# A change to a kernel

A Trainium2 kernel in Tile. Each change is traced through the code before it is run; then its result is given, and at the end why.

## The inputs

From the reference program:

~~~python
D_MODEL = 1024
BATCH = 1
SEQ = 256
DEPTH = 2
D_MIX = D_MODEL
SB_WIDTH = D_MIX // 2
CONV_WIDTH = D_MIX - SB_WIDTH
SB_HEAD_DIM = 64
SB_HEADS = SB_WIDTH // SB_HEAD_DIM
CONV_K = 3
Q_BLOCK = 128
D_FF = 7 * D_MODEL // 2
N_EXPERTS = 8
TOP_K = 2
D_PLE = 256
N_DENSE = (DEPTH + 1) // 2
N_MOE = DEPTH // 2
D_IN_PROJ = 3 * SB_WIDTH + 3 * CONV_WIDTH
EPS = 1e-6
kernel_name = "hybrid_stickbreak_shortconv_moe_ple"
_drawn_inputs = setup_inputs
def setup_inputs(seed: int = 0) -> dict:
    key = jax.random.key(seed)
    ks = jax.random.split(key, 24)
    def nrm(k, shape, scale):
        return jax.random.normal(k, shape, jnp.float32) * scale
    def gain(k, shape):
        return 1.0 + 0.02 * jax.random.normal(k, shape, jnp.float32)
    return {
        "x": nrm(ks[0], (BATCH, SEQ, D_MODEL), 1.0),
        "p": nrm(ks[1], (DEPTH, BATCH, SEQ, D_PLE), 1.0),
        "mix_norm_g": gain(ks[2], (DEPTH, D_MODEL)),
        "w_in": nrm(ks[3], (DEPTH, D_MODEL, D_IN_PROJ), D_MODEL ** -0.5),
        "q_norm_g": gain(ks[4], (DEPTH, SB_HEAD_DIM)),
        "k_norm_g": gain(ks[5], (DEPTH, SB_HEAD_DIM)),
        "conv_w": nrm(ks[6], (DEPTH, CONV_K, CONV_WIDTH), CONV_K ** -0.5),
        "conv_b": nrm(ks[7], (DEPTH, CONV_WIDTH), 0.02),
        "attn_out_g": gain(ks[8], (DEPTH, SB_WIDTH)),
        "conv_out_g": gain(ks[9], (DEPTH, CONV_WIDTH)),
        "w_o": nrm(ks[10], (DEPTH, D_MIX, D_MODEL), D_MIX ** -0.5),
        "ffn_norm_g": gain(ks[11], (DEPTH, D_MODEL)),
        "dense_w1": nrm(ks[12], (N_DENSE, D_MODEL, D_FF), D_MODEL ** -0.5),
        "dense_w3": nrm(ks[13], (N_DENSE, D_MODEL, D_FF), D_MODEL ** -0.5),
        "dense_w2": nrm(ks[14], (N_DENSE, D_FF, D_MODEL), D_FF ** -0.5),
        "router_w": nrm(ks[15], (N_MOE, D_MODEL, N_EXPERTS), D_MODEL ** -0.5),
        "moe_w1": nrm(ks[16], (N_MOE, N_EXPERTS, D_MODEL, D_FF), D_MODEL ** -0.5),
        "moe_w3": nrm(ks[17], (N_MOE, N_EXPERTS, D_MODEL, D_FF), D_MODEL ** -0.5),
        "moe_w2": nrm(ks[18], (N_MOE, N_EXPERTS, D_FF, D_MODEL), D_FF ** -0.5),
        "ple_norm_g": gain(ks[19], (DEPTH, D_MODEL)),
        "ple_gate_w": nrm(ks[20], (DEPTH, D_MODEL, D_MODEL), D_MODEL ** -0.5),
        "ple_proj_w": nrm(ks[21], (DEPTH, D_PLE, D_MODEL), D_PLE ** -0.5),
    }
def setup_inputs(seed=0):
    import zlib
    import numpy as np
    out = dict(_drawn_inputs(seed))
    spreads = {}
    factors = {'q_norm_g': 3.925,
     'k_norm_g': 7.594,
     'attn_out_g': 2.98,
     'conv_out_g': 2.71,
     'ple_norm_g': 29.512,
     'ffn_norm_g': 3.111}
    for name, (base, spread) in spreads.items():
        noise = np.random.default_rng([zlib.crc32(name.encode()), seed]).standard_normal(out[name].shape)
        drawn = base * np.exp(spread * noise) if base else spread * noise
        out[name] = __import__('jax').numpy.asarray(drawn.astype(out[name].dtype))
    for name, factor in factors.items():
        out[name] = (out[name] * factor).astype(out[name].dtype)
    return out
~~~

## The kernel

This version passes the check below. Parts that the changes do not touch are left out, as marked.

~~~python
from contextlib import ExitStack
import concourse.bass as bass
import concourse.tile as tile
from concourse import mybir
from concourse._compat import with_exitstack
F32 = mybir.dt.float32
BF16 = mybir.dt.bfloat16
F32R = mybir.dt.float32r
I32 = mybir.dt.int32
AF = mybir.ActivationFunctionType
ALU = mybir.AluOpType
AX = mybir.AxisListType
PSUM = bass.MemoryType.PSUM
P = 128
D = 1024
S = 256
NT = S // P
KD = D // P
NE = 8
NH = 8
DH = 64
NB = 7
PART = 1024
NPART = 5
LOADS = 13
EMB = 2
SPB = 2
EPS = 1e-6
G_MIX, G_FFN, G_PLE = 0, 16, 32
G_ATT, G_CONV = 48, 56
C_W, C_B = 64, 88
G_Q, G_K = 96, 98
ROUTER = 100
NPAR = 164
C_ID, C_LT, C_IOTA, C_E = 0, 128, 256, 384
NCONST = 448
@with_exitstack
def trunk(ctx: ExitStack, tc: tile.TileContext, a, out):
    nc = tc.nc
    pool = lambda name, bufs=1, **k: ctx.enter_context(tc.tile_pool(name=name, bufs=bufs, **k))
    const = pool("const")
    state = pool("state")
    rawp = pool("rawp", 14)
    wp = pool("wp", NPART)
    xp = pool("xp", 1)
    small = pool("small", 2)
    junkp = pool("junkp", 1)
    acc = pool("acc", 4, space=PSUM)
    mm = pool("mm", 2, space=PSUM)
    tp = pool("tp", 2, space=PSUM)
    tc.keep_in_program_order(nc.scalar.preload_act_table_set("natural_log_exp_and_others"))
    par = const.tile([P, NPAR], F32, name="par")
    nc.sync.dma_start(par, a["par"])
    cst = const.tile([P, NCONST], F32, name="cst")
# ... lines 55 to 58 left out
    mhalf = const.tile([P, 8], F32, name="mhalf")
    nc.vector.memset(mhalf, -0.5)
    gtr = const.tile([P, P], F32R, name="gtr")
    onesr = const.tile([P, P], F32R, name="onesr")
    one1 = const.tile([P, 1], F32, name="one1")
    nc.vector.memset(one1, 1.0)
    gqk = const.tile([P, 2], F32, name="gqk")
    nc.vector.scalar_tensor_tensor(gqk, par[:, G_Q:G_Q + 2], 0.125, par[:, G_K:G_K + 2],
                                   op0=ALU.mult, op1=ALU.mult)
    h = [state.tile([P, D], F32, name=f"h{t}") for t in range(NT)]
    def load(src, w=2048, n=1):
        raw = rawp.tile([P, w], F32, tag="raw", name="raw")
        for i in range(n):
            cs = slice(i * w // n, (i + 1) * w // n)
            nc.sync.dma_start(raw[:, cs], src[:, cs])
        return raw
    def split(raw, w=PART, pieces=1, eng=nc.vector):
        wh = wp.tile([P, w], F32R, tag="wh", name="wh")
        wl = wp.tile([P, w], F32R, tag="wl", name="wl")
        n = w // pieces
        for i in range(pieces):
            cs = slice(i * n, (i + 1) * n)
            nc.scalar.copy(wh[:, cs], raw[:, cs])
            eng.tensor_sub(wl[:, cs], raw[:, cs], wh[:, cs].bitcast(F32))
        return wh, wl
    def emb(l):
        return [(a["pT"][l].rearrange("p k s -> p (k s)"), S), (a["w_p"][l], D)]
    plan = []
    for l in range(2):
# ... lines 88 to 98 left out
    for i, x in enumerate(plan):
        if isinstance(x, list):
            flat += x[:4] + late
            late = x[4:]
            if i + 1 == len(plan) or not isinstance(plan[i + 1], list):
                flat += late
                late = []
        else:
            flat.append(x)
    plan = flat
    parts = [(x, c) for x in plan for c in range(-(-x[0].shape[-1] // PART))]
    ready = []
    raws = {}
    used = [0]
    pieces = [2]
    ahead = [NPART]
    def loads(upto):
        for i in range(len(ready), min(upto, len(parts))):
            (src, n), c = parts[i]
            if i not in raws:
                w = src.shape[-1]
                raw = load(src, w, 2 if i < 4 else 1)
                for j in range(-(-w // PART)):
                    raws[i + j] = raw[:, j * PART:min(w, (j + 1) * PART)]
    def prepare(upto, eng=nc.vector):
        loads(upto)
        while len(ready) < min(upto, len(parts)):
            i = len(ready)
            n = parts[i][0][1]
            raw = raws.pop(i)
            ready.append([x.rearrange("p (k n) -> p k n", n=n) for x in split(raw, raw.shape[-1], pieces[0], eng)])
    def weights(src=None, n=None, once=False, keep=0):
        if src is not None:
            width = src.shape[-1]
            raw = load(src, width)
            pw = min(width, PART)
            p = [[x.rearrange("p (k n) -> p k n", n=n) for x in split(raw[:, c:c + pw], pw)]
                 for c in range(0, width, pw)]
        else:
            (src, n), _ = parts[used[0]]
            i0, m = used[0], -(-src.shape[-1] // PART)
            used[0] += m
# ... lines 141 to 145 left out
        def at(k):
            c = k // kp
            if once and c not in seen:
                seen.add(c)
                if c:
                    prepare(i0 + c + ahead[0])
            return [x[:, k % kp, :] for x in p[c]]
        return at
    def mm3(ps, lh, ll, rh, rl, start, stop):
        nc.tensor.matmul(ps, ll, rh, start=start, stop=False)
        nc.tensor.matmul(ps, lh, rl, start=False, stop=False)
        nc.tensor.matmul(ps, lh, rh, start=False, stop=stop)
    def rstd(dst, ss, n):
        ms = small.tile(list(ss.shape), F32, tag="ms", name="ms")
        nc.vector.tensor_scalar(ms, ss, 1.0 / n, EPS, op0=ALU.mult, op1=ALU.add)
        nc.gpsimd.tensor_tensor(dst, ms, mhalf[:, 0:ss.shape[-1]], op=ALU.pow)
    class TokenRstd:
        def __init__(self, src=None):
            self.src = src or h
            self.ss = small.tile([P, 2, NT], F32, tag="ss", name="ss")
            self.r = None
        def part(self, n):
            for t in range(NT):
                junk = junkp.tile([P, 512], BF16, tag="junk", name="junk")
                nc.scalar.activation(junk, self.src[t][:, n * 512:(n + 1) * 512], AF.Square,
                                     accum_out=self.ss[:, n, t:t + 1])
        def done(self):
            nc.vector.tensor_add(self.ss[:, 0, :], self.ss[:, 0, :], self.ss[:, 1, :])
            self.r = small.tile([P, NT], F32, tag="r", name="r")
            rstd(self.r, self.ss[:, 0, :], D)
    def scaled_split(dh, dl, src, g):
        nc.scalar.activation(dh, src, AF.Identity, scale=g)
        nc.vector.scalar_tensor_tensor(dl, src, g, dh.bitcast(F32), op0=ALU.mult, op1=ALU.subtract)
    def x_tiles(raw=False):
        return [rawp.tile([P, KD, S], F32R, tag="raw", name=n) if raw else xp.tile([P, KD, S], F32R, tag=n, name=n)
                for n in ("xh", "xl")]
    class Transposed:
        def __init__(self, g0, other=(mm, "mm"), raw=False, src=None):
            self.g0, self.other, self.src = g0, other, src or h
            self.h, self.l = x_tiles(raw)
            self.rs = TokenRstd(self.src)
        def step(self, k):
            pts = []
            for kk, (pl, tag) in enumerate(((tp, "t"), self.other)):
                pts.append(pl.tile([P, 512], F32, tag=tag, name="pt"))
                for t in range(NT):
                    nc.tensor.transpose(pts[kk][:, t * P:(t + 1) * P],
                                        self.src[t][:, (k + kk) * P:(k + kk + 1) * P], ident)
            for kk in range(2):
                scaled_split(self.h[:, k + kk, :], self.l[:, k + kk, :], pts[kk][:, 0:S],
                             par[:, self.g0 + k + kk:self.g0 + k + kk + 1])
        def rest(self):
            self.step(4)
            self.step(6)
            if ahead[0] < NPART:
                ahead[0] = NPART
                prepare(used[0] - 2 + NPART)
            self.rs.part(0)
            self.rs.part(1)
            self.rs.done()
    def run(chunks, between=()):
        between = dict(between)
        for i, c in enumerate(chunks):
            c()
            for f in between.get(i, ()):
                f()
    def gemm_tokens(xh, xl, k0s, pss, done, srcs=None, first=False, final=False):
        chunks = []
        held = {}
        def chunk(i, t, ks=range(4)):
            if t == 0 and 0 in ks:
                held[i] = weights(*((srcs[i], 512) if srcs is not None else ()))
            if i == 0 and t == 0 and 0 in ks:
                held["ps"] = pss()
            ts = slice(t * P, (t + 1) * P)
            for k in ks:
                kk = k0s[i] + k
                mm3(held["ps"][t], xh[:, kk, ts], xl[:, kk, ts], *held[i](k),
                    start=(i == 0 and k == 0), stop=(i == len(k0s) - 1 and k == 3))
            if i == len(k0s) - 1 and 3 in ks:
                done(t, held["ps"][t])
        def halves(i, t):
            if i == 0:
                held["c"] = [held["ps"][t], *pss(1)]
            for c in range(2):
                cs = slice(c * S, (c + 1) * S)
                ps = held["c"][c][:, 0:S]
                for k in range(4):
                    kk = k0s[i] + k
                    mm3(ps, xh[:, kk, t * P:(t + 1) * P], xl[:, kk, t * P:(t + 1) * P], *[x[:, cs] for x in held[i](k)],
                        start=(i == 0 and k == 0), stop=(i == len(k0s) - 1 and k == 3))
                if i == len(k0s) - 1:
                    done(t, [ps, ps], (c,))
        def both(i):
            for k in range(4):
                for t in range(NT):
                    chunk(i, t, (k,))
        for i in range(len(k0s)):
            if i == 0 and first:
                chunks += [lambda: both(0), lambda: None]
                continue
            for t in range(NT):
                f = halves if final and t == NT - 1 else chunk
                chunks.append(lambda i=i, t=t, f=f: f(i, t))
        return chunks
    def banks(name, pl=acc, tag="acc"):
        return lambda n=NT: [pl.tile([P, 512], F32, tag=tag, name=name) for _ in range(n)]
    def mixer(l, xt, after):
        with tc.tile_pool(name="att", bufs=2) as ap, tc.tile_pool(name="att1", bufs=1) as a1:
            if l == 0:
                xh, xl = x_tiles()
                rs = TokenRstd()
                xsq = rawp.tile([P, KD, S], F32, tag="raw", name="xsq")
                raw = rawp.tile([P, 4, 512], F32, tag="raw", name="raw")
                xr = rawp.tile([P, KD, S], F32, tag="raw", name="xr")
                ready.extend([wp.tile([P, 2, 512], F32R, tag=n, name=n) for n in ("wh", "wl")] for _ in range(2))
# ... lines 262 to 266 left out
                for k in range(KD):
                    scaled_split(xh[:, k, :], xl[:, k, :], xr[:, k, :], par[:, G_MIX + k:G_MIX + k + 1])
                    if k < 4:
                        wh, wl = [x[:, k % 2, :] for x in ready[k // 2]]
                        nc.scalar.copy(wh, raw[:, k, :])
                        nc.vector.tensor_sub(wl, raw[:, k, :], wh.bitcast(F32))
                    nc.gpsimd.tensor_mul(xsq[:, k, :], xr[:, k, :], xr[:, k, :])
# ... lines 274 to 278 left out
            qk = rawp.tile([P, 2, 4, S], F32, tag="raw", name="qk")
            qT, kT = qk[:, 0], qk[:, 1]
            vg = {}
            def v_g():
                if not vg:
                    t = rawp.tile([P, 2, 1024], F32, tag="raw", name="vg")
                    vg["v"] = t[:, 0].rearrange("p (t d) -> p t d", t=NT)
                    vg["g"] = t[:, 1].rearrange("p (c s) -> p c s", c=4)
                return vg["v"], vg["g"]
            qn = rawp.tile([P, 2 * NT, 512], F32, tag="raw", name="qn")
            def tokens_in():
                pq = tp.tile([P, 512], F32, tag="t", name="pq")
                for t in range(NT):
                    nc.tensor.matmul(pq[:, t:t + 1], xsq[:, 0, t * P:(t + 1) * P], one1, start=True, stop=True)
                rs.r = small.tile([P, NT], F32, tag="r", name="r")
                rstd(rs.r, pq[:, 0:NT], D)
                nc.sync.dma_start(cst, a["cst"])
            def consts():
                gt = rawp.tile([P, P], F32, tag="raw", name="gt")
                nc.sync.dma_start(gt, a["gt"])
                nc.gpsimd.tensor_copy(gtr, gt)
                nc.gpsimd.tensor_copy(onesr, one1.broadcast_to([P, P]))
            def load_h():
                for t in range(NT):
                    nc.sync.dma_start(h[t], a["x"][t])
            def qkv_done(j):
                def done(t, ps):
# ... lines 306 to 311 left out
                    s8 = small.tile([P, NH], F32, tag="s8", name="s8")
                    nc.vector.reduce_sum(s8, n.rearrange("p (a d) -> p a d", d=DH), axis=AX.X)
                    r8 = small.tile([P, NH], F32, tag="r8", name="r8")
# ... lines 315 to 320 left out
            def head_T(j, t):
                def go():
                    pt = tp.tile([P, 512], F32, tag="t", name="pt")
                    n = qn[:, j * NT + t, :]
                    for c in range(4):
                        nc.tensor.transpose(pt[:, c * P:(c + 1) * P], n[:, c * P:(c + 1) * P], ident)
                    pv = pt.rearrange("p (c q) -> p c q", q=P)
                    if j == 0:
                        nc.vector.tensor_copy(qT[:, :, t * P:(t + 1) * P], pv)
                    else:
                        nc.scalar.activation(kT[:, :, t * P:(t + 1) * P], pv, AF.Identity, scale=gqk[:, l:l + 1])
                return go
            rbc = a1.tile([P, S], F32, tag="rbc", name="rbc")
            r2bc = a1.tile([P, S], F32, tag="r2bc", name="r2bc")
            def spread():
                rb = a1.tile([P, NT, P], F32, tag="bs", name="rb")
                prb = tp.tile([P, 512], F32, tag="t", name="prb")
                for t in range(NT):
                    nc.vector.tensor_scalar(rb[:, t, :], onesr.bitcast(F32), rs.r[:, t:t + 1], None, op0=ALU.mult)
                    nc.tensor.matmul(prb[:, t * P:(t + 1) * P], rb[:, t, :], ident, start=True, stop=True)
                nc.scalar.copy(rbc, prb[:, 0:S])
                nc.scalar.activation(r2bc, prb[:, 0:S], AF.Square)
            mh, ml = x_tiles(True)
            sqs = [a1.tile([P, S], F32, tag=f"sqs{i}", name="sqs") for i in range(2)]
            def mixed(i, k, src):
                gcol = (G_ATT, G_CONV)[i] + l * 4 + k
                scaled_split(mh[:, i * 4 + k, :], ml[:, i * 4 + k, :], src, par[:, gcol:gcol + 1])
                if k == 0:
                    nc.scalar.activation(sqs[i], src, AF.Square)
                else:
                    sq = ap.tile([P, S], F32, tag="sqk", name="sqk", bufs=1)
                    nc.scalar.activation(sq, src, AF.Square)
                    nc.gpsimd.tensor_add(sqs[i], sqs[i], sq)
            mask = lt.rearrange("p (o q) -> p o q", o=1).broadcast_to([P, 2, P])
            hd = {}
            def scores(i):
                hp, hs = i // 2, slice(i % 2 * DH, (i % 2 + 1) * DH)
                z = acc.tile([P, 512], F32, tag="acc", name="z")
                nc.tensor.matmul(z[:, 0:S], kT[hs, hp, 0:P], qT[hs, hp, :], start=True, stop=True)
                nc.tensor.matmul(z[:, S:S + P], kT[hs, hp, P:S], qT[hs, hp, P:S], start=True, stop=True)
                zz = z[:, 0:384]
                tt = ap.tile([P, 384], F32, tag="tt", name="tt", bufs=6)
# ... lines 363 to 365 left out
                sp = ap.tile([P, 3, P], F32, tag="sp", name="sp", bufs=SPB)
# ... lines 367 to 369 left out
                sph = ap.tile([P, 3, P], F32R, tag="sph", name="sph")
                nc.scalar.copy(sph, sp)
                spl = ap.tile([P, 3, P], F32R, tag="spl", name="spl")
                nc.gpsimd.tensor_sub(spl, sp, sph.bitcast(F32))
                nc.vector.scalar_tensor_tensor(tt, zz, 0.0, tt, op0=ALU.min, op1=ALU.subtract)
                hd[i] = (sph, spl, tt)
            def weigh(i):
                sph, spl, lb = hd[i]
                later = acc.tile([P, 512], F32, tag="acc", name="later")
                for n, x in enumerate((spl, sph)):
                    nc.tensor.matmul(later[:, 0:384], gtr, x.rearrange("p c q -> p (c q)"),
                                     start=(n == 0), stop=False)
                for n, x in enumerate((spl, sph)):
                    nc.tensor.matmul(later[:, P:S], onesr, x[:, 2, :], start=False, stop=(n == 1))
                nc.vector.tensor_sub(lb, lb, later[:, 0:384])
                nc.scalar.activation(lb, lb, AF.Exp)
# ... lines 386 to 388 left out
            def values(i):
                hp, hs = i // 2, slice(i % 2 * DH, (i % 2 + 1) * DH)
                w = hd.pop(i)
                v = vg["v"]
                if i % 2 == 0:
                    hd["po"] = tp.tile([P, 512], F32, tag="t", name="po")
                po = hd["po"]
                hc = slice(i * DH, (i + 1) * DH)
                nc.tensor.matmul(po[hs, 0:S], v[:, 0, hc], w.rearrange("p c q -> p (c q)")[:, 0:S],
                                 start=True, stop=False)
                nc.tensor.matmul(po[hs, P:S], v[:, 1, hc], w[:, 2, :], start=False, stop=True)
                if i % 2 == 1:
                    mixed(0, hp, po[:, 0:S])
            held = {}
            def conv_chunk(j, c):
                if c % 2 == 0:
                    held["w"] = weights()
                ps = mm.tile([P, 512], F32, tag="mm", name="pu")
                ms = slice(c % 2 * P, (c % 2 + 1) * P)
                for k in range(KD):
                    wh, wl = held["w"](k)
# ... lines 410 to 416 left out
                else:
                    bs = a1.tile([P, S], F32, tag="bs", name="bs")
                    nc.vector.tensor_mul(bs, ps[:, 0:S], rbc)
                    cv = ap.tile([P, S], F32, tag="cv", name="cv")
# ... lines 421 to 432 left out
            for j in range(3):
                cs = gemm_tokens(xh, xl, (0, 4), banks("pj"), qkv_done(j), first=(l == 0 and j == 0))
                chunks += cs
            for j in range(3):
                for c in range(4):
# ... lines 438 to 459 left out
            def part_rstd(i):
                pss_ = tp.tile([P, 512], F32, tag="t", name="pss")
                for t in range(NT):
                    nc.tensor.matmul(pss_[:, t:t + 1], sqs[i][:, t * P:(t + 1) * P], one1,
                                     start=True, stop=True)
                rm[i] = small.tile([P, NT], F32, tag=f"rm{i}", name="rm")
                rstd(rm[i], pss_[:, 0:NT], 512)
                while wait:
                    wait.pop(0)()
            def out_done(i, n):
                def done(t, ps):
                    def add():
                        hn = h[t][:, n * 512:(n + 1) * 512]
                        nc.vector.scalar_tensor_tensor(hn, ps, rm[i][:, t:t + 1], hn, op0=ALU.mult, op1=ALU.add)
                    if rm[i] is None:
                        wait.append(add)
                    else:
                        add()
                return done
            part = lambda i, n: gemm_tokens(mh, ml, (i * 4,), banks("po"), out_done(i, n))
            (c0, c1), (c2, c3), (c4, c5), (c6, c7) = part(0, 0), part(0, 1), part(1, 0), part(1, 1)
            c0(); c1()
            part_rstd(0)
# ... lines 483 to 489 left out
            c7()
            return nxt
    def hidden_T(m, fp):
        pt = tp.tile([P, 512], F32, tag="t", name="pt")
        for c in range(4):
            nc.tensor.transpose(pt[:, c * P:(c + 1) * P], m[:, c * P:(c + 1) * P], ident)
        th = fp.tile([P, 4, P], F32R, tag="th", name="th")
        tl = fp.tile([P, 4, P], F32R, tag="tl", name="tl")
        pv = pt.rearrange("p (c q) -> p c q", q=P)
        nc.scalar.copy(th, pv)
        nc.vector.tensor_sub(tl, pv, th.bitcast(F32))
        return th, tl
    def dense(l, xt, fill, nxt):
        with tc.tile_pool(name="ffn", bufs=4) as fp:
            xh, xl = xt.h, xt.l
            accs = [[None] * 2 for _ in range(NT)]
            def down_part(b, hf, hts, w, n, t):
                if accs[t][n] is None:
                    accs[t][n] = acc.tile([P, 512], F32, tag="acc", name="y")
                th, tl = hts[t]
                for c in range(2):
                    mm3(accs[t][n], th[:, hf * 2 + c, :], tl[:, hf * 2 + c, :],
                        *[x[:, n * 512:(n + 1) * 512] for x in w(c)],
                        start=(b == 0 and hf == 0 and c == 0),
                        stop=(b == NB - 1 and hf == 1 and c == 1))
            def down(b, hf, hts):
                w = weights()
                for n in range(2):
                    for t in range(NT):
                        down_part(b, hf, hts, w, n, t)
            prev = None
            for b in range(NB):
                ss = {}
                ms = {}
                def gate_done(t, ps):
                    ss[t] = fp.tile([P, 512], F32, tag="s", name="s", bufs=2)
                    nc.scalar.activation(ss[t], ps, AF.Silu, scale=xt.rs.r[:, t:t + 1])
                def up_done(t, ps):
                    ms[t] = fp.tile([P, 512], F32, tag="m", name="m", bufs=2)
                    nc.vector.scalar_tensor_tensor(ms[t], ps, xt.rs.r[:, t:t + 1], ss[t],
                                                   op0=ALU.mult, op1=ALU.mult)
# ... lines 531 to 542 left out
                hts = [hidden_T(ms[0], fp)]
                down(b - 1, 1, prev)
                if b == NB - 1:
                    fill[0]()
                hts.append(hidden_T(ms[1], fp))
                prev = hts
            for f in fill[1:]:
                f()
            w = [weights(), weights()]
            x = None
            for n in range(2):
                for t in range(NT):
                    for hf in range(2):
                        down_part(NB - 1, hf, prev, w[hf], n, t)
                    if n == 1:
                        if x is None:
                            x = nxt()
                        x.step(t * 2)
                for t in range(NT):
                    hn = h[t][:, n * 512:(n + 1) * 512]
                    nc.vector.tensor_add(hn, hn, accs[t][n])
            return x
    class Parts:
        def __init__(self):
            self.hh = rawp.tile([P, NT, D], F32R, tag="raw", name="hh")
            self.hl = rawp.tile([P, NT, D], F32R, tag="raw", name="hl")
        def part(self, n, t):
            cs = slice(n * 512, (n + 1) * 512)
            nc.scalar.copy(self.hh[:, t, cs], h[t][:, cs])
            nc.vector.tensor_sub(self.hl[:, t, cs], h[t][:, cs], self.hh[:, t, cs].bitcast(F32))
    class Route:
        def __init__(self, l):
            self.l = l
            self.rs = TokenRstd()
            self.split = Parts()
            self.hT = xp.tile([P, KD, S], F32, tag="xh", name="hT")
            self.lg = [mm.tile([P, 512], F32, tag="mm", name="plg") for _ in range(NT)]
            self.rg = const.tile([P, KD, NE], F32, tag="rg", name="rg")
            nc.vector.tensor_mul(self.rg, par[:, ROUTER:ROUTER + 64].rearrange("p (k e) -> p k e", e=NE),
                                 par[:, G_FFN + l * 8:G_FFN + l * 8 + 8]
                                 .rearrange("p (k o) -> p k o", o=1).broadcast_to([P, KD, NE]))
            self.bits = const.tile([P, 2, P], BF16, tag="bits", name="bits")
            nc.vector.tensor_copy(self.bits[:, 0, :], lt)
            nc.vector.tensor_copy(self.bits[:, 1, :], onesr.bitcast(F32))
        def half(self, n, t):
            pt = tp.tile([P, 4, P], F32, tag="t", name="pt")
            for k in range(4):
                nc.tensor.transpose(pt[:, k, :], h[t][:, (n * 4 + k) * P:(n * 4 + k + 1) * P], ident)
            ts = slice(t * P, (t + 1) * P)
            if t == 0:
                nc.scalar.copy(self.hT[:, n * 4:n * 4 + 4, ts], pt)
            else:
                nc.vector.tensor_copy(self.hT[:, n * 4:n * 4 + 4, ts], pt)
        def step(self, k):
            self.half(0, k // 2)
        def logits(self, n, t):
            for k in range(n * 4, n * 4 + 4):
                nc.tensor.matmul(self.lg[t][:, 0:NE], self.hT[:, k, t * P:(t + 1) * P], self.rg[:, k, :],
                                 start=(k == 0), stop=(k == KD - 1))
        def choose(self, mp, rp):
            self.mp, self.rp = mp, rp
            sh4 = [P, NT, NE, NE]
            lg = rp.tile([P, NT, NE], F32, tag="lg", name="lg")
            nc.scalar.copy(lg[:, 0, :], self.lg[0][:, 0:NE])
            nc.vector.tensor_copy(lg[:, 1, :], self.lg[1][:, 0:NE])
            own = lg.rearrange("p t (e o) -> p t e o", o=1).broadcast_to(sh4)
            oth = lg.rearrange("p t (o f) -> p t o f", o=1).broadcast_to(sh4)
            big = rp.tile(sh4, F32, tag="big", name="big")
            eq = rp.tile(sh4, F32, tag="eq", name="eq")
            nc.vector.tensor_tensor(eq, oth, own, op=ALU.is_equal)
            nc.vector.tensor_tensor(big, oth, own, op=ALU.is_gt)
            eqf = eq.rearrange("p t e f -> p t (e f)")
            nc.vector.tensor_mul(eqf, eqf, cst[:, C_E:C_E + 64].rearrange("p (o x) -> p o x", o=1)
                                 .broadcast_to([P, NT, 64]))
            nc.vector.tensor_add(big, big, eq)
            rank = rp.tile([P, NT, NE], F32, tag="rank", name="rank")
            nc.vector.reduce_sum(rank, big, axis=AX.X)
            sel = mp.tile([P, NT, NE], F32, tag="sel", name="sel")
            selb = rp.tile([P, NT, NE], BF16, tag="selb", name="selb")
            nc.vector.tensor_single_scalar(selb, rank, 1.5, op=ALU.is_lt)
            nc.vector.tensor_single_scalar(sel, rank, 1.5, op=ALU.is_lt)
            pp = tp.tile([P, 512], F32, tag="t", name="ppos")
            ltb, oneb = self.bits[:, 0, :], self.bits[:, 1, :]
            nc.tensor.matmul(pp[:, 0:8], ltb, selb[:, 0, :], start=True, stop=True)
            nc.tensor.matmul(pp[:, 8:16], ltb, selb[:, 1, :], start=True, stop=False)
            nc.tensor.matmul(pp[:, 8:16], oneb, selb[:, 0, :], start=False, stop=True)
            nc.tensor.matmul(pp[:, 16:24], oneb, selb[:, 0, :], start=True, stop=False)
            nc.tensor.matmul(pp[:, 16:24], oneb, selb[:, 1, :], start=False, stop=True)
            pos = mp.tile([P, NT, NE], F32, tag="pos", name="pos")
            nc.vector.tensor_copy(pos.rearrange("p t e -> p (t e)"), pp[:, 0:16])
            self.sel, self.pos, self.lgs, self.cnts = sel, pos, lg, pp
        def counts(self):
            cmax = self.rp.tile([P, 1], F32, tag="cmax", name="cmax")
            nc.vector.reduce_max(cmax, self.cnts[:, 16:24], axis=AX.X)
            self.cnt = self.mp.tile([P, 1], I32, tag="cnt", name="cnt")
            nc.vector.tensor_copy(self.cnt, cmax)
        def gates(self):
            mp, rp, r, lg = self.mp, self.rp, self.rs.r, self.lgs
            bc = lambda c: c.rearrange("p (t o) -> p t o", o=1).broadcast_to([P, NT, NE])
            self.r = mp.tile([P, NT], F32, tag="rk", name="rk")
            nc.vector.tensor_copy(self.r, r)
            nc.vector.tensor_mul(lg, lg, bc(r))
            top = rp.tile([P, NT], F32, tag="top", name="top")
            nc.vector.reduce_max(top, lg, axis=AX.X)
            gate = mp.tile([P, NT, NE], F32, tag="gate", name="gate")
            nc.vector.tensor_sub(gate, lg, bc(top))
            nc.scalar.activation(gate, gate, AF.Exp)
            nc.vector.tensor_mul(gate, gate, self.sel)
            den = rp.tile([P, NT], F32, tag="den", name="den")
            nc.vector.reduce_sum(den, gate, axis=AX.X)
            nc.vector.reciprocal(den, den)
            nc.vector.tensor_mul(gate, gate, bc(den))
            self.gate = gate
    class Gather:
        def __init__(self, rt, pos, es, mp, parts, raw):
            self.rt, self.n, self.mp, self.parts = rt, len(es), mp, parts
            self.sl = mp.tile([P, NT, self.n, P], F32R, tag="sl", name="sl")
            for t in range(NT):
                for i, e in enumerate(es):
                    nc.vector.tensor_scalar(self.sl[:, t, i, :], iota, pos[:, t, e], rt.sel[:, t, e],
                                            op0=ALU.is_equal, op1=ALU.mult)
            self.h, self.l = x_tiles(raw)
        def step(self, k, pl=tp, tag="t", apart=False):
            w = self.n * P
            pts = []
            for kk in range(2):
                if apart or not pts:
                    pt = pl.tile([P, 512], F32, tag=tag, name="pg")
                pts.append(pt[:, 0:w] if apart else pt[:, kk * S:kk * S + w])
                i = 0
                for t in range(NT):
                    for src in (self.parts.hl, self.parts.hh):
                        nc.tensor.matmul(pts[kk], src[:, t, (k + kk) * P:(k + kk + 1) * P],
                                         self.sl[:, t, :, :].rearrange("p i s -> p (i s)"),
                                         start=(i == 0), stop=(i == 2 * NT - 1))
                        i += 1
            for kk in range(2):
                gc = G_FFN + self.rt.l * 8 + k + kk
                scaled_split(self.h[:, k + kk, 0:w], self.l[:, k + kk, 0:w], pts[kk],
                             par[:, gc:gc + 1])
        def slots(self, i):
            pt = tp.tile([P, 512], F32, tag="t", name="psl")
            sl = [self.sl[:, t, i, :].bitcast(F32) for t in range(NT)]
            for t in range(NT):
                nc.tensor.transpose(pt[:, t * P:(t + 1) * P], sl[t], ident)
            for t in range(NT):
                nc.tensor.matmul(pt[:, S:S + 1], sl[t], self.rt.r[:, t:t + 1], start=(t == 0), stop=(t == NT - 1))
            slT = self.mp.tile([P, S], F32R, tag="slT", name="slT")
            rk = self.mp.tile([P, 1], F32, tag="rslot", name="rslot")
            nc.scalar.copy(rk, pt[:, S:S + 1])
            nc.scalar.copy(slT, pt[:, 0:S])
            return slT, rk
    def expert_up(ws, b, g, i, rk, fp):
        ts = slice(i * P, (i + 1) * P)
        st = {}
        def chunk(j, hf):
            if hf == 0:
                st[j] = mm.tile([P, 512], F32, tag="mm", name="pe")
            w = weights(ws[j](b, hf), 512) if ws else weights(once=True)
            for k in range(4):
                kk = hf * 4 + k
                mm3(st[j], g.h[:, kk, ts], g.l[:, kk, ts], *w(k),
                    start=(kk == 0), stop=(kk == KD - 1))
            if hf == 1:
                if j == 0:
                    st["s"] = fp.tile([P, 512], F32, tag="s", name="s")
                    nc.scalar.activation(st["s"], st[0], AF.Silu, scale=rk())
                else:
                    st["m"] = fp.tile([P, 512], F32, tag="m", name="m")
                    nc.vector.scalar_tensor_tensor(st["m"], st[1], rk(), st["s"], op0=ALU.mult, op1=ALU.mult)
        return [lambda j=j, hf=hf: chunk(j, hf) for j in range(2) for hf in range(2)], st
    def expert_down(w2, b, ht, ys):
        st = []
        def chunk(hf):
            if hf == 0:
                st.extend(ht())
            if b == 0 and hf == 0:
                ys.extend(acc.tile([P, 512], F32, tag="acc", name="y") for _ in range(2))
            th, tl = st
            w = weights(w2(b, hf), D) if w2 else weights(once=True)
            for c in range(2):
                for n in range(2):
                    mm3(ys[n], th[:, hf * 2 + c, :], tl[:, hf * 2 + c, :],
                        *[x[:, n * 512:(n + 1) * 512] for x in w(c)],
                        start=(b == 0 and hf == 0 and c == 0), stop=(b == NB - 1 and hf == 1 and c == 1))
        return [lambda: chunk(0), lambda: chunk(1)]
    def y_split(ys, y, n):
        if not y:
            t = rawp.tile([P, 2, D], F32R, tag="raw", name="y")
            y.extend((t[:, 0], t[:, 1]))
        ns = slice(n * 512, (n + 1) * 512)
        nc.scalar.copy(y[0][:, ns], ys[n])
        nc.vector.tensor_sub(y[1][:, ns], ys[n], y[0][:, ns].bitcast(F32))
    def combine(hin, hout, y, slT, gcol, n, pl=tp, tag="t", late=None):
        ns = slice(n * 512, (n + 1) * 512)
        for t in range(NT):
            pc = pl.tile([P, 512], F32, tag=tag, name="pc")
            nc.tensor.matmul(pc, slT[:, t * P:(t + 1) * P], y[1][:, ns], start=True, stop=False)
            nc.tensor.matmul(pc, slT[:, t * P:(t + 1) * P], y[0][:, ns], start=False, stop=True)
            add = (lambda t=t, pc=pc: nc.vector.scalar_tensor_tensor(
                hout[t][:, ns], pc, gcol(t), hin[t][:, ns], op0=ALU.mult, op1=ALU.add))
            if late is None:
                add()
            else:
                late.append(add)
    class Moe:
        def __init__(self, rt, m1, mp):
            self.rt, self.m1, self.mp, self.out = rt, m1, mp, None
        def pair(self, p, parts):
            return Gather(self.rt, self.rt.pos, [slice(e, e + 1) for e in (2 * p, 2 * p + 1)], self.mp,
                          parts, p % 2 == 1)
        def route(self):
            mp, rt = self.mp, self.rt
            n = len(ready)
            rt.logits(0, 0)
            rt.logits(0, 1)
            rt.rs.part(0)
            prepare(n + 1)
            rt.half(1, 0)
            rt.half(1, 1)
            rt.logits(1, 0)
            rt.logits(1, 1)
            rt.split.part(1, 0)
            rt.split.part(1, 1)
            rt.choose(self.m1, self.m1)
            g = self.pair(0, rt.split)
            rt.counts()
            rt.rs.part(1)
            rt.rs.done()
            prepare(n + 2)
            for i, k in enumerate(range(0, KD, 2)):
                g.step(k, *((acc, "acc") if i % 2 else (tp, "t")), apart=True)
            rt.gates()
            return g
        def main(self, first, fill):
            mp, rt = self.mp, self.rt
            col = lambda e: slice(e, e + 1)
            g = {0: first}
            sT = {}
            ys = {e: [] for e in range(NE)}
            yp = {e: [] for e in range(NE)}
            ht = None
            split = None
            def back(e, n, **where):
                if self.out is None:
                    t = rawp.tile([P, NT, D], F32, tag="raw", name="hout")
                    self.out = [t[:, 0], t[:, 1]]
                combine(self.out if e else h, self.out, yp[e], sT[e][0], lambda t: rt.gate[:, t, col(e)], n, **where)
            for e in range(NE):
                for b in range(NB):
                    up, st = expert_up(None, b, g[e // 2], e % 2, lambda: sT[e][1], mp)
                    pe_, pb = (e, b - 1) if b else (e - 1, NB - 1)
                    dn = expert_down(None, pb, lambda: ht, ys[pe_]) if pe_ >= 0 else ()
                    up[0]()
                    more = e % 2 == 1 and e < NE - 1
                    if more and b == 2:
                        split = Parts()
                        split.part(0, 0)
                        split.part(0, 1)
                    if (e, b) == (0, 1):
                        ht = hidden_T(ht, mp)
                    if b == 0:
                        sT[e] = g[e // 2].slots(e % 2)
                    up[1]()
                    if b == 1 and e:
                        back(e - 1, 0)
                    up[2]()
                    if b == 1 and e:
                        back(e - 1, 1)
                    up[3]()
                    if more:
                        if b == 2:
                            split.part(1, 0)
                            split.part(1, 1)
                            g[e // 2 + 1] = self.pair(e // 2 + 1, split)
                        if 3 <= b < 7:
                            g[e // 2 + 1].step((b - 3) * 2)
                    if dn:
                        dn[0]()
                    ht = hidden_T(st["m"], mp) if dn else st["m"]
                    if dn:
                        dn[1]()
                        if (e, b) == (NE - 1, EMB):
                            for f in fill:
                                f()
                        if pb == NB - 1:
                            y_split(ys[pe_], yp[pe_], 0)
                            y_split(ys[pe_], yp[pe_], 1)
            e = NE - 1
            ahead[0] = 1
            def down(w, hf, n):
                for c in range(2):
                    mm3(ys[e][n], ht[0][:, hf * 2 + c, :], ht[1][:, hf * 2 + c, :],
                        *[x[:, n * 512:(n + 1) * 512] for x in w(c)], start=False, stop=(hf == 1 and c == 1))
            w = weights()
            down(w, 0, 0)
            down(w, 0, 1)
            w = weights()
            prepare(used[0] + 1)
# ... lines 842 to 847 left out
            back(e, 1, pl=acc, tag="acc", late=late)
            return late
        def over(self):
            rt, mp = self.rt, self.mp
            pos2 = self.m1.tile([P, NT, NE], F32, tag="pos2", name="pos2")
            nc.vector.tensor_single_scalar(pos2, rt.pos, float(-P), op=ALU.add)
            split = Parts()
            for n in range(2):
                for t in range(NT):
                    split.part(n, t)
            with tc.For_i(0, NE, 1) as e:
                ce = bass.ds(e, 1)
                g = Gather(rt, pos2, [ce], mp, split, False)
                for k in range(0, KD, 2):
                    g.step(k)
# ... lines 863 to 873 left out
    def embedding(srcs=None):
        st = {}
        def go(t, n):
            if not st:
                st["pp"] = rawp.tile([P, NT, D], F32, tag="raw", name="pp")
                st["p"], st["w"] = [weights(*x) for x in srcs] if srcs else (weights(), weights(keep=1))
            ts = slice(t * P, (t + 1) * P)
            ns = slice(n * 512, (n + 1) * 512)
            ps = mm.tile([P, 512], F32, tag="mm", name="ppp")
            for k in range(2):
                mm3(ps, *[x[:, ts] for x in st["p"](k)], *[x[:, ns] for x in st["w"](k)],
                    start=(k == 0), stop=(k == 1))
            nc.scalar.copy(st["pp"][:, t, ns], ps)
        return [lambda t=t, n=n: go(t, n) for t in range(NT) for n in range(2)], lambda: st["pp"]
    def gated_embedding(l, pp, xt, p2, nxt=None, src=None):
        def done(n):
            def f(t, ps, part=range(2)):
                for c in part:
                    cs = slice(n * 512 + c * S, n * 512 + (c + 1) * S)
                    sg = p2.tile([P, S], F32, tag="sm"[c], name="sg")
                    src_ = ps[c] if isinstance(ps, list) else ps[:, c * S:(c + 1) * S]
                    nc.scalar.activation(sg, src_, AF.Sigmoid, scale=xt.rs.r[:, t:t + 1])
                    nc.vector.tensor_mul(sg, sg, pp()[:, t, cs])
                    if l == 0:
                        nc.vector.tensor_add(h[t][:, cs], h[t][:, cs], sg)
                    else:
                        nc.vector.tensor_add(sg, sg, xt.src[t][:, cs])
                        nc.sync.dma_start(out[t][:, cs], sg)
            return f
        c = []
        for n in range(2):
            c += gemm_tokens(xt.h, xt.l, (0, 4), banks("pgate"), done(n),
                             None if src is None else [src[n, 0], src[n, 1]], final=(l == 1 and n == 1))
        between = {0: [xt.rest]}
        res = {}
        if nxt is not None:
            def make():
                res["x"] = nxt()
                res["x"].step(0)
            between[6] = [make, lambda: res["x"].step(2)]
        run(c, between)
        return res.get("x")
    with tc.manual_schedule(engines={mybir.EngineType.PE}):
        ffn = mixer(0, None, lambda: Transposed(G_FFN, (acc, "acc")))
        prep, pp = embedding()
        xt = dense(0, ffn, prep, lambda: Transposed(G_PLE, raw=True))
        with tc.tile_pool(name="ple2", bufs=2) as p2:
            mix = gated_embedding(0, pp, xt, p2, lambda: Transposed(G_MIX + 8))
        rt = mixer(1, mix, lambda: Route(1))
        rt.split.part(0, 0)
        rt.split.part(0, 1)
        with tc.tile_pool(name="moe1", bufs=1) as m1, tc.tile_pool(name="moe2", bufs=2) as mp:
            prep, pp = embedding()
            moe = Moe(rt, m1, mp)
            pieces[0] = 1
            def last(pp, src=None, late=()):
                xt = Transposed(G_PLE + 8, src=moe.out)
                xt.step(0)
                xt.step(2)
                for f in late:
                    f()
                gated_embedding(1, pp, xt, mp, None, src)
            with tc.manual_schedule(engines={mybir.EngineType.Activation, mybir.EngineType.DVE}):
                loads(len(ready) + 2 * LOADS)
                late = moe.main(moe.route(), prep)
                ahead[0] = 3
# ... lines 940 to 946 left out
def _layout(inp):
# ... lines 948 to 950 left out
    def rows(w, kb, nb):
        lead = w.shape[:-2]
        k, n = w.shape[-2:]
        w = w.reshape(*lead, k // (kb * P), kb, P, n // nb, nb)
        i = len(lead)
        w = w.transpose(*range(i), i + 3, i, i + 2, i + 1, i + 4)
        return c(w.reshape(*lead, n // nb, k // (kb * P), P, kb * nb))
    def down(w):
        lead = w.shape[:-2]
        w = w.reshape(*lead, NB, 2, 2, P, D)
        i = len(lead)
        return c(w.transpose(*range(i), i, i + 1, i + 3, i + 2, i + 4).reshape(*lead, NB, 2, P, 2 * D))
    w_in = np.empty((2, 6, 2, P, 2048), np.float32)
    w_in[:, 0:3] = rows(f["w_in"][:, :, 0:1536], 4, 512)
# ... lines 965 to 983 left out
    cst[:, C_E:C_E + 64] = (e[None, :] < e[:, None]).reshape(1, 64)
    return {
        "x": c(f["x"].reshape(NT, P, D)),
        "xT": c(f["x"].reshape(S, KD, P).transpose(2, 1, 0)),
# ... lines 988 to 1002 left out
def kernel(**inputs):
# ... lines 1004 to 1008 left out
    aps = {n: nc.dram_tensor(n, v.shape, mybir.dt.from_np(v.dtype), kind="ExternalInput").ap()
           for n, v in arrays.items()}
    out = nc.dram_tensor("out", (NT, P, D), F32, kind="ExternalOutput").ap()
    with tile.TileContext(nc) as tc:
        trunk(tc, aps, out)
    r = run_bass_kernel_spmd(nc, [arrays], core_ids=[0])
    return r.results[0]["out"].reshape(1, S, D)
~~~

## The check

Each version is built for the chip and then run in the instruction-level simulator with its race detector on. The run must end, and the outputs must be finite and agree with the reference within bounds. A version can fail by a data race, a semaphore race, a deadlock, NaN or inf, wrong values, a read of memory that it has not written, or a refusal by the build. The simulator fills memory that was never written with NaN and refuses most reads of bytes that still belong to an earlier tile. Tile gives a tile its slot at its first write; tiles of one tag take their slots in the order in which the code first writes them, while other ready work may be reordered; a deadlock over slots is found when the kernel is built. The race detector takes semaphore waits and drains, with what follows from them, as order. Queue order serves between TensorE's matmuls and transposes, except in the row-tile case below; on another engine it does not order a compute instruction's write after an earlier compute instruction's read, whatever the distance. It also counts as data races, when nothing orders them, two engines on one PSUM bank and 32-partition quadrant, reads included; two matmuls from different row tiles of one tiling mode into one bank and quadrant; and two Pool instructions in which different Q7 cores both read or both write the same 16 partitions, the cores being counted from each operand's start partition. A wait on an engine's compute instruction covers its earlier compute instructions. Most reads of SBUF or PSUM bytes last written under another tensor's name are refused, padding included.

## Change 1, to the kernel above

~~~diff
--- before.py
+++ after.py
@@ -564,12 +564,16 @@
             return x
     class Parts:
         def __init__(self):
-            self.hh = rawp.tile([P, NT, D], F32R, tag="raw", name="hh")
-            self.hl = rawp.tile([P, NT, D], F32R, tag="raw", name="hl")
+            self.x = {}
         def part(self, n, t):
-            cs = slice(n * 512, (n + 1) * 512)
-            nc.scalar.copy(self.hh[:, t, cs], h[t][:, cs])
-            nc.vector.tensor_sub(self.hl[:, t, cs], h[t][:, cs], self.hh[:, t, cs].bitcast(F32))
+            if n not in self.x:
+                self.x[n] = rawp.tile([P, 2, NT, 512], F32R, tag="raw", name="hx")
+            hh, hl = self.x[n][:, 0, t, :], self.x[n][:, 1, t, :]
+            hn = h[t][:, n * 512:(n + 1) * 512]
+            nc.scalar.copy(hh, hn)
+            nc.vector.tensor_sub(hl, hn, hh.bitcast(F32))
+        def block(self, k, t):
+            return [self.x[k // 4][:, i, t, k % 4 * P:(k % 4 + 1) * P] for i in (1, 0)]
     class Route:
         def __init__(self, l):
             self.l = l
@@ -671,8 +675,8 @@
                 pts.append(pt[:, 0:w] if apart else pt[:, kk * S:kk * S + w])
                 i = 0
                 for t in range(NT):
-                    for src in (self.parts.hl, self.parts.hh):
-                        nc.tensor.matmul(pts[kk], src[:, t, (k + kk) * P:(k + kk + 1) * P],
+                    for src in self.parts.block(k + kk, t):
+                        nc.tensor.matmul(pts[kk], src,
                                          self.sl[:, t, :, :].rearrange("p i s -> p (i s)"),
                                          start=(i == 0), stop=(i == 2 * NT - 1))
                         i += 1
@@ -811,9 +815,10 @@
                         back(e - 1, 1)
                     up[3]()
                     if more:
-                        if b == 2:
+                        if b == 5:
                             split.part(1, 0)
                             split.part(1, 1)
+                        if b == 2:
                             g[e // 2 + 1] = self.pair(e // 2 + 1, split)
                         if 3 <= b < 7:
                             g[e // 2 + 1].step((b - 3) * 2)
~~~

### Trace

1. The diff, hunk by hunk.
- Hunk 1, `Parts`: the two tiles `hh`, `hl` of shape [P, NT, D] give way to one tile per column half, `self.x[n]`, shape [P, 2, NT, 512] F32R, pool `rawp`, tag "raw", name "hx", created on the first `part(n, t)`. A new method `block(k, t)` reads `self.x[k // 4]`.
- Hunk 2, `Gather.step`: the stationary operand of the gather matmuls comes from `self.parts.block(k + kk, t)`. PSUM tiles and flags are unchanged.
- Hunk 3, `Moe.main`: `split.part(1, 0)` and `split.part(1, 1)` move from b == 2 to b == 5. The `pair` call stays at b == 2.

2. Size. The new tile holds 2 × 2 × 512 × 4 = 8192 bytes per partition. Each old tile held 2 × 1024 × 4 = 8192 bytes, as does a `load` tile of width 2048. The "raw" slot size stays at 8 KiB with 14 slots, and a `Parts` object still takes two tiles.

3. Indexing. `part` writes the high part to `self.x[n][:, 0, t, :]` and the low part to `self.x[n][:, 1, t, :]`. `block` returns i in (1, 0), low then high, as the old `(self.parts.hl, self.parts.hh)` did. For k = 0, half 0, columns 0:128, which is h columns 0:128. For k = 3, half 0, columns 384:512. For k = 4, half 1, columns 0:128, which is h columns 512:640. For k = 7, half 1, columns 384:512, h columns 896:1024. These equal the old slices `(k + kk) * P:(k + kk + 1) * P`. Each operand is [128, 128] F32R in SBUF, contiguous within each partition, at a multiple of 512 bytes. The ScalarE copy and the VectorE subtraction work on [128, 512] slices that start at partition 0.

4. Is every half written before its first read?
- `route`: half 0 is written by `rt.split.part(0, 0)` and `(0, 1)` after `mixer(1, ...)`, half 1 by `rt.split.part(1, 0)` and `(1, 1)` ahead of `g.step`. Closed.
- `over`: all four parts are written ahead of the `For_i` loop.
- `main`, e in {1, 3, 5}: `step((b - 3) * 2)` gives b = 3 → k 0, 1; b = 4 → k 2, 3; b = 5 → k 4, 5; b = 6 → k 6, 7. Half 0 is written at b = 2. At b = 5 the `if b == 5:` block stands above the `step` call, so `self.x[1]` exists and is written for both t before `block(4, t)`. `Gather.__init__` at b = 2 only stores `parts`, so no missing key arises.

5. Does h change between b = 2 and b = 5? In `back`, `combine(self.out if e else h, self.out, ...)` writes `self.out`, and reads h only for e = 0. No printed line of `main` writes h, so the later copy sees the same values. Lines 842 to 847 come after the loop.

6. Neighbours of the moved instructions. ScalarE, VectorE and TensorE run in program order here under `manual_schedule`. At b = 5 the ScalarE queue holds the Silu of `up[1]` and weight splits from `prepare`, then the two copies into "hx", then the `scaled_split` activations of `step(4)`. The copies need only h and a slot. The gather matmuls depend on them through the tile's access history, for which Tile generates the waits. No explicit wait was removed.

7. Slots of "raw": can the ScalarE copy at b = 5 block on a slot that only a later instruction frees? Long-lived tiles first. `hout` is held from e = 1, b = 1. The `y` tile of expert e − 1 is written at b = 0 and last read by `back` at b = 1. `x_tiles(raw)` uses "raw" for pairs 1 and 3: two tiles, first written by `step(0)` at b = 3 of e = 1 and e = 5, held through the next two experts. `pp` appears only at e = 7, where `more` is false.
Old code: `hh`, `hl` both live from b = 2 to `step(6)` at b = 6.
New code: `x[0]` lives from b = 2 to `step(2)` at b = 4, `x[1]` from b = 5 to b = 6.
At e = 1 or 5: b = 2 holds hout + 1 = 2 (old 3); b = 3, 4 hold hout + 1 + 2 = 4 (old 5); b = 5, 6 hold 4 (old 5). At e = 3 pair 1's tiles are still held: 4 throughout (old 5). The count never rises.

8. Weight loads in the same tag. `loads(len(ready) + 2 * LOADS)` traces up to 13 tiles of 2048 columns once, before `route`. Later loads come from `prepare`, where `loads(upto)` is followed by splitting every part below `upto`. A new raw tile of two parts therefore has its first part split in the same call and its second in the next call. At the program point of `split.part(1, 0)` at b = 5, at most one or two weight tiles have readers later in program order. Those, plus hout and two gather tiles, make at most 5 of 14 slots held past this point. All other earlier "raw" tiles have their last readers earlier in the queues, `x[0]` included, whose last matmul is in `step(2)` at b = 4. Tiles of one tag are first written in code order, so later loads cannot take the slot ahead of `x[1]`. The copy obtains a slot, and no cycle forms. Lines 141 to 145 of `weights` are left out; this count uses the printed calls.

9. The start of the MoE phase, where the 13 loads press against 14 slots. In the old code `part(0, 0)` wrote both `hh` and `hl` ahead of the loads. In the new code only `x[0]` precedes them, and `x[1]` is first written in `route`, after the 13 loads in code order. Is that a deadlock? Upper count: `x[0]` + 13 loads = 14 slots, plus at most one half-split weight tile from before. `x[1]` then needs a release by instructions earlier than `rt.split.part(1, 0)`. Only `prepare(n + 1)` precedes it; `prepare(n + 2)` comes after.

10. Step 9 in both parities. `loads` covers parts n to n + 25, with n = `len(ready)`.
Case A, n starts a fresh tile: 13 new tiles are loaded, 14 slots are full with `x[0]`, and `prepare(n + 1)` splits one part of two, freeing nothing. `x[1]` would wait on a ScalarE copy behind itself: a cycle.
Case B, part n is the second half of a tile already loaded: that tile, then parts n + 1 to n + 25 need 13 new tiles, total 1 + 1 + 13 = 15. `prepare(n + 1)` frees one, the 13th load takes it, and 14 are full again. `x[1]` is again without a slot.

11. Does any other release come first? `x[0]` is read by `g.step`, after `part(1, 0)` and dependent on nothing that frees it earlier: its readers sit on TensorE behind `choose` and the `sl` writes, which are on VectorE behind the `tensor_sub` into `x[1]`. The weight tiles are freed by ScalarE copies behind the blocked copy, in manual order. In the old code the surplus loads simply waited on the sync queue while `hh`, `hl` already held slots. The parts in this window are expert weights; `expert_up` and `expert_down` consume 4 × 512 and 2 × 1024 columns, 2048 each, so two parts per tile holds. The plan lines 88 to 98 are left out; the embedding sources are consumed at e = 7, outside this window. The count of 14 follows from printed constants.

12. Weighing. Indices, values, operand legality and write-before-read all close, and the slot count in the expert loop falls. One fault remains: `x[1]` of the route split is first written after 13 loads that, with `x[0]`, fill all 14 "raw" slots, and every release lies behind the blocked ScalarE copy in a fixed order. This holds in both parities and is met when the kernel is built, before any run. The forecast is a deadlock over slots.

Verdict before the run: it deadlocks (chance of passing: 17 in 100).

### Result

The version deadlocked.

~~~text
DeadlockException: Deadlock detected!
Tile hx_4838 (needed by I-4839, InstTensorCopy from kernel.py::573) is waiting for a slot of tag 'raw' of pool 'rawp' (bufs=14); all of that tag's slots are held by hx_4763, raw_4776, raw_4778, raw_4780, raw_4782, raw_4784, raw_4786, raw_4788, raw_4790, raw_4792, raw_4794, raw_4796, raw_4798, raw_4800.
If the tiles on a line above must be live at the same time, raise bufs= for their tag or give some of them another tag.
  line 1017, in kernel: with tile.TileContext(nc) as tc:
~~~

## Trying a fix

Steps 9 to 11 found it: hx_4763 is the route's `x[0]`, raw_4776 to raw_4800 are the 13 loads, and hx_4838 is `x[1]`, refused in 14 slots. A repair can leave one slot until `rt.split.part(1, 0)`; one tile fewer in the opening `loads` does so.

~~~diff
--- before.py
+++ after.py
@@ -940,5 +940,5 @@
                 gated_embedding(1, pp, xt, mp, None, src)
             with tc.manual_schedule(engines={mybir.EngineType.Activation, mybir.EngineType.DVE}):
-                loads(len(ready) + 2 * LOADS)
+                loads(len(ready) + 2 * LOADS - 2)
                 late = moe.main(moe.route(), prep)
                 ahead[0] = 3
~~~

Two parts fewer are one tile fewer in both parities: `x[0]`, 12 loads and `x[1]` make 14; an older half-split tile is released by `prepare(n + 1)` first. The last load is traced later, by a `prepare` in the expert loop, where step 8 counts at most 5 slots held. Left-out lines 141 to 145 and a second squeeze at b == 5 are the remaining risk, and it is small. Chance of passing: 86 in 100.

The patched version passed the check.

The run confirms that with one tile fewer in `loads(len(ready) + 2 * LOADS - 2)` the kernel builds and its outputs agree in the simulator; the patched version was not run on a chip. It does not show which parity of step 10 holds. The patch cures the fault and keeps the whole change. It gives up one early load, which is now traced in the expert loop. Writing both halves ahead of `loads` is another place to mend, but that was not run.

## Why change 1 failed

The rule: tiles of one tag take their slots at their first writes, in code order, as the check's statement on slots has it, and each slot stays taken until the tile's last use, read or write, is done; the build's message names the holders. Before the change `rt.split.part(0, 0)` wrote both `hh` and `hl`, so the split held its two slots ahead of `loads(len(ready) + 2 * LOADS)`, and the surplus loads simply waited on the sync queue.

On a chip. The build stops while the instructions are being ordered, so no program exists and nothing reaches a chip.

The trace in hindsight. Steps 9 to 11 decided it, and they hold: the count of 14, and no release of these slots ahead of `rt.split.part(1, 0)`. The parity in step 10 stays open, since in case B the leftover tile is freed by `prepare(n + 1)` and the holders are the same in number and kind. Steps 8 and 11 leaned on left-out lines of `weights` and of the plan. The patched version keeps the new indexing and the split at b == 5, and its pass agrees with steps 3 to 5 and 8.

To carry over. When a change delays the first write of a tile past other first writes of the same tag, such as a burst of prefetch loads, count the tag's holders at the new first write against `bufs`. Where they fill it, check that some holder is released without itself waiting for that write.
